# A change to a kernel

A Trainium2 kernel in Tile for eight cores. Each change is traced through the code before it is run; then its result is given, and at the end why.

## The inputs

From the reference program:

~~~python
D_MODEL = 2048
BATCH = 1
SEQ = 256
DEPTH = 2
CHUNK = 64
Q_BLOCK = 128
N_A = DEPTH // 2
N_B = DEPTH - N_A
PLE_DIM = 256
RMS_EPS = 1e-6
NEG_INF = -1e30
SB_HEAD_DIM = 128
SB_HEADS = D_MODEL // SB_HEAD_DIM
SB_WIDTH = SB_HEADS * SB_HEAD_DIM
QK_NOPE_DIM = 128
QK_ROPE_DIM = 64
V_HEAD_DIM = 128
MLA_HEADS = D_MODEL // V_HEAD_DIM
Q_LORA_RANK = D_MODEL // 4
KV_LORA_RANK = D_MODEL // 4
MLA_WIDTH = MLA_HEADS * V_HEAD_DIM
QK_HEAD_DIM = QK_NOPE_DIM + QK_ROPE_DIM
ROPE_THETA = 10000.0
DEPTH_2 = 1
MIX_WIDTH = D_MODEL
ATTN_WIDTH = MIX_WIDTH // 2
CONV_WIDTH = MIX_WIDTH - ATTN_WIDTH
N_HEADS = 8
HEAD_DIM = ATTN_WIDTH // N_HEADS
QK_DIM = HEAD_DIM // 2
CONV_K = 3
D_FF = ((8 * D_MODEL + 3 * 256 - 1) // (3 * 256)) * 256
N_BUCKETS = 32
MAX_DISTANCE = 128
NORM_EPS = 1e-6
SUBLN_EPS = 1e-5
IN_COLS = 3 * ATTN_WIDTH + 3 * CONV_WIDTH
_drawn_inputs = setup_float32
def setup_float32(seed=0):
    out = dict(first_inputs(seed))
    for name, value in second_inputs(seed + 1).items():
        if name != "x":
            out[name + "_2"] = value
    return out
def setup_float32(seed=0):
    import zlib
    import numpy as np
    out = dict(_drawn_inputs(seed))
    spreads = {}
    factors = {'lambda_q2_2': 8.0,
     'lambda_k2_2': 8.0,
     'subln_gain_2': 31.068,
     'conv_norm_gain_2': 22.538,
     'norm_ffn_post_2': 2.675,
     'lambda_q1_2': 64.0,
     'lambda_k1_2': 8.0}
    for name, (base, spread) in spreads.items():
        noise = np.random.default_rng([zlib.crc32(name.encode()), seed]).standard_normal(out[name].shape)
        drawn = base * np.exp(spread * noise) if base else spread * noise
        out[name] = __import__('jax').numpy.asarray(drawn.astype(out[name].dtype))
    for name, factor in factors.items():
        out[name] = (out[name] * factor).astype(out[name].dtype)
    return out
def setup_inputs():
    return {k: jnp.asarray(v).astype(jnp.bfloat16) for k, v in setup_float32(0).items()}
~~~

## The kernel

This version passes the check below. Parts that the changes do not touch are left out, as marked.

~~~python
import math
import ml_dtypes
import numpy as np
import concourse.bass as bass
from concourse import mybir
BF = mybir.dt.bfloat16
F32 = mybir.dt.float32
ALU = mybir.AluOpType
ACT = mybir.ActivationFunctionType
AX = mybir.AxisListType
ALL8 = ("core_a", "core_b", "hbm")
GROUPS = [list(range(8))]
NEG = -1e30
D = 2048
T = 256
EPS = 1e-6
def input_shard_spec():
    c3 = (None, None, ALL8)
    return {
        "norm_post": (None, ALL8),
        "w_out_a": c3,
        "w_uq": c3,
# ... lines 23 to 36 left out
def bucket(n):
    if n < 16:
        return n
    v = 16 + int(math.log(n / 16.0) / math.log(8.0) * 16 + 1e-9)
    return min(v, 31)
# ... lines 42 to 67 left out
    def __init__(self, tc, engine):
        self.tc, self.engine = tc, engine
    def __getattr__(self, name):
        call = getattr(self.engine, name)
        def ordered(*args, **how):
            return self.tc.keep_in_program_order(call(*args, **how))
        return ordered
class PoolOrder:
    def __init__(self, tc):
        self.tc, self.last = tc, None
    def run(self, call, ins=lambda r: r):
        if self.last is None:
            r = call()
        else:
            with self.tc.issue_after(self.last.ins):
                r = call()
        self.last = ins(r)
        return r
    def tensor_tensor(self, *args):
        return self.run(lambda: self.tc.nc.gpsimd.tensor_tensor(*args))
class Exchange:
    def __init__(self, tc, outs, sems, pool):
        self.pool = pool
        self.ctx = tc.collective(replica_groups=GROUPS, shared_outs=outs, sems=sems)
        self.cc = self.ctx.__enter__()
        self.n = 0
    def send(self, dst, src, **how):
        sem = self.cc.sems[self.n]
        self.n += 1
        inc = self.pool.run(lambda: self.cc.remote_dma_broadcast_einops(dst, src, remote_sem=sem, **how), lambda _: self.cc.last_trigger)
        self.cc.wait_inc(sem, inc, acquire=[dst])
    def close(self):
        self.ctx.__exit__(None, None, None)
def kernel(tc, ins, outs):
    from contextlib import ExitStack
    with ExitStack() as es:
        body(tc, tc.nc, ins, outs, es)
HALF = "R p f -> S p R f"
ROW = "R p f -> S (R p) f"
def body(tc, nc, ins, outs, es):
    G, SY = nc.gpsimd, nc.sync
    V, S, PE = [InOrder(tc, e) for e in (nc.vector, nc.scalar, nc.tensor)]
    PO = PoolOrder(tc)
    def load(out, in_, **how):
        tc.keep_in_program_order(SY.dma_start(out=out, in_=in_, **how))
    cst = es.enter_context(tc.sbuf_pool(name="cst", bufs=1))
# ... lines 114 to 119 left out
    def ps(shape=(128, 256), dt=F32):
        return psp.tile(list(shape), dt, tag="ps", name="ps")
    def t1k(dt=F32, tag="t1k", bufs=8):
        return tmp.tile([128, 256], dt, tag=tag, name=tag, bufs=bufs)
    def b1k(tag, bufs=3):
        return t1k(BF, tag, bufs)
# ... lines 126 to 132 left out
    def vec(ap):
        return ap.rearrange("(c p) -> c p", p=128)
    def wview(ap):
        return ap.rearrange("(c p) n -> p c n", p=128)
    xr = wp.tile([128, 2, D], BF, tag="w", name="xr")
    xv = ins["x"][0].rearrange("(b p) n -> p b n", p=128)
    def load_x(eng, i):
        return eng.dma_start(out=xr[:, :, i * 512:(i + 1) * 512], in_=xv[:, :, i * 512:(i + 1) * 512])
    idt = cst.tile([128, 128], BF, name="idt")
    gra = cst.tile([16, 128], BF, name="gra")
    G.dma_start(out=gra[:], in_=vec(ins["norm_pre"][0]))
# ... lines 144 to 154 left out
    def wtile(name):
        return wp.tile([128, 16, 256], BF, tag="w", name=name)
    def load_cols(name, view, n=8):
        t = wtile(name)
        step = 16 // n
        for i in range(n):
            load(out=t[:, i * step:(i + 1) * step, :], in_=view[:, i * step:(i + 1) * step, :])
        return t
    wia = wview(ins["w_in_a"][0])
    def load_a(name, o):
        return load_cols(name, wia[:, :, bass.ds(pid * 256 + o * D, 256)], 4)
    wk, wq = load_a("wk", 1), load_a("wq", 0)
    cb = cst.tile([128, 6, 128], BF, name="cb")
    cbv = cb_d[:, :].rearrange("p (k n) -> p k n", n=128)
    load(out=cb[:, 0:2], in_=cbv[:, 0:2])
    neg_u, mask_a, mask_b, anti, dup64, same32b = [cb[:, i, :] for i in range(6)]
    wg, wv = load_a("wg", 3), load_a("wv", 2)
    off = {}
    nrow = 0
    wz = cst.tile([128, 256], BF, name="wz")
    V.memset(wz[:], 0.0)
    gr = cst.tile([128, 128], BF, name="gr")
    V.memset(gr[:], 0.0)
    def rows(name, ap, n, eng=G):
        nonlocal nrow
        eng.dma_start(out=gr[nrow:nrow + n, :], in_=ap)
        off[name] = nrow
        nrow += n
# ... lines 183 to 196 left out
    ptt = cst.tile([128, 2], F32, name="ptt")
    load(out=ptt[:], in_=pt_d[bass.ds(pid, 1), :, :].rearrange("o p k -> (o p) k"))
    sel = cst.tile([8, 256], BF, name="sel")
    G.dma_start(out=sel[:], in_=sel_d[:, :])
    selq, selkv = sel[:, 0:128], sel[:, 128:256]
    lamr = act.tile([128, 4, 64], BF, name="lamr")
    for i, nm in enumerate(("lambda_q1_2", "lambda_k1_2", "lambda_q2_2", "lambda_k2_2")):
        G.dma_start(out=lamr[:, i, :], in_=ins[nm][0].partition_broadcast(128))
    oh = act.tile([32, 384], BF, name="oh")
    G.dma_start(out=oh[:], in_=oh_d[:, :])
    rb = act.tile([32, 1], BF, name="rb")
    G.dma_start(out=rb[:], in_=ins["rel_bias_2"][:, :])
    xo = act.tile([128, 2, 256], BF, name="xo")
    load(out=xo[:], in_=ins["x"][0].rearrange("(b p) n -> p b n", p=128)[:, :, bass.ds(pid * 256, 256)])
    pr = act.tile([128, 2, 2, 256], BF, name="pr")
    load(out=pr[:], in_=ins["p"][:, 0].rearrange("d (b p) n -> p d b n", p=128))
    wpp = act.tile([128, 2, 2, 256], BF, name="wpp")
    load(out=wpp[:], in_=ins["w_ple_proj"][:, :, :].rearrange("d (c p) n -> p d c n", p=128))
    woa = load_cols("woa", wview(ins["w_out_a"][0]))
    wpg0 = load_cols("wpg0", wview(ins["w_ple_gate"][0]))
    LNQ_A, LNQ_B, LNQ_2 = -0.5 * math.log(128.0), -0.5 * math.log(192.0), -0.5 * math.log(64.0)
    cs = cst.tile([128, 8], F32, name="cs")
    for i, val in enumerate((EPS, 1e-5, LNQ_A, LNQ_B, LNQ_2)):
        V.memset(cs[:, i:i + 1], val)
    ones = cst.tile([128, 128], BF, name="ones")
    V.memset(ones[:], 1.0)
    neg_1 = cst.tile([128, 128], BF, name="neg_1")
    V.memset(neg_1[:], -1.0)
    ones128 = cst.tile([128, 128], BF, name="ones128")
    V.memset(ones128[:], 1.0 / 128)
    sel2048 = cst.tile([8, 128], BF, name="sel2048")
    V.memset(sel2048[:], 1.0 / 2048)
    sel1024 = cst.tile([8, 128], BF, name="sel1024")
    V.memset(sel1024[:], 1.0 / 1024)
    identf = cst.tile([128, 128], F32, name="identf")
    V.tensor_copy(identf[:], ident)
    def rsqrt(dst, src, scale=1.0, eps=0, ln_scale=None, power=-0.5):
        t = tmp.tile(list(src.shape), F32, tag="ln%d" % src.shape[-1], name="ln", bufs=3)
        S.activation(t[:], src, ACT.Ln, bias=cs[0:src.shape[0], eps:eps + 1], scale=scale)
        bias = 0.0 if ln_scale is None else cs[0:src.shape[0], ln_scale:ln_scale + 1]
        S.activation(dst, t[:], ACT.Exp, scale=power, bias=bias)
        return t
    def rsqrt0(dst, src):
        t = tmp.tile(list(src.shape), F32, tag="ln%d" % src.shape[-1], name="ln", bufs=3)
        S.activation(t[:], src, ACT.Ln)
        S.activation(dst, t[:], ACT.Exp, scale=-0.5)
        return t
    EXP_LN, EXP_TANH = "natural_log_exp_and_others", "exp_and_others"
    def sigmoid(dst, src):
        t = t1k(F32, "sgm", 3)
        n = src.shape[0]
        S.activation(t[0:n, :], src, ACT.Exp, scale=-1.0)
        S.activation(t[0:n, :], t[0:n, :], ACT.Ln, bias=1.0)
        S.activation(dst, t[0:n, :], ACT.Exp, scale=-1.0)
    scr = cst.tile([128, 16], BF, name="scr")
    ngate = 0
    def gate(ap):
        nonlocal ngate
        load(out=scr[0:1, ngate:ngate + 1], in_=ap)
        ngate += 1
    wrm = psw.tile([128, 512], F32, name="wrm")
    def warm(n):
        for _ in range(n):
            PE.matmul(wrm[:, 0:256], lhsT=wz[:, 0:128], rhs=wz[:], start=True, stop=True)
    xT = agp.tile([128, 16, 256], BF, tag="ag", name="xT")
    xg = agp.tile([128, 16, 256], BF, tag="ag", name="xg")
    ssq8 = act.tile([128, 2, 4], F32, name="ssq8")
    ssq = act.tile([128, 2], F32, name="ssq")
    junk = agp.tile([128, 2, 512], BF, tag="ag", name="junk")
    gpre0 = cst.tile([128, 16], F32, name="gpre0")
    warm(11)
    def transpose_x(q):
        pt = ps((128, 4, 256), BF)
        for c in range(4):
            for b in range(2):
                PE.transpose(pt[:, c, b * 128:(b + 1) * 128], xr[:, b, (4 * q + c) * 128:(4 * q + c + 1) * 128], ident)
        return pt
    def take_x(q, pt):
        if q == 1:
            for c in range(4):
                S.activation(xg[:, 4 * q + c, :], pt[:, c, :], ACT.Identity, scale=gpre0[:, 4 * q + c:4 * q + c + 1])
        else:
            V.tensor_tensor(xg[:, 4 * q:4 * q + 4, :], pt[:], gpre0[:, 4 * q:4 * q + 4].unsqueeze(2).to_broadcast([128, 4, 256]), ALU.mult)
        for b in range(2):
            S.activation(junk[:, b, :], xr[:, b, q * 512:(q + 1) * 512], ACT.Square, accum_out=ssq8[:, b, q:q + 1])
    def k_part(q):
        for h in range(2):
            for c in range(4 * q, 4 * q + 4):
                PE.matmul(pks[h][:], lhsT=wk[:, c, h * 128:(h + 1) * 128], rhs=xg[:, c, :], start=c == 0, stop=c == 15)
# ... lines 286 to 298 left out
    rt_a = act.tile([128, 2], F32, name="rt_a")
# ... lines 300 to 303 left out
    def mm(p, lhsTs, rhss, start=True, stop=True):
        n = len(lhsTs)
        for i in range(n):
            PE.matmul(p, lhsT=lhsTs[i], rhs=rhss[i], start=start and i == 0, stop=stop and i == n - 1)
    def cols(w, m, n=128):
        return [w[:, c, m * 128:m * 128 + n] for c in range(16)]
# ... lines 310 to 315 left out
    r_a = act.tile([128, 256], F32, name="r_a", tag="rx", bufs=2)
    V.tensor_copy(r_a[:], prb[:])
    rq_a = act.tile([128, 256], F32, name="rq_a", tag="rx", bufs=2)
    V.tensor_scalar(rq_a[:], prb[:], 128.0 ** -0.5, None, ALU.mult)
    mm(pqs[1][:], cols(wq, 1), xgs)
    kT = act.tile([128, 2, 256], BF, name="kT", tag="bk")
    qT = act.tile([128, 2, 256], BF, name="qT", tag="bq")
# ... lines 323 to 326 left out
    r_ah = act.tile([128, 256], F32, name="r_ah", tag="rr", bufs=4)
    V.tensor_scalar(r_ah[:], r_a[:], 0.5, None, ALU.mult)
    zs, wts = [], []
    def z_scores(h):
        z = ps((128, 384))
        PE.matmul(z[:, 0:256], lhsT=kT[:, h, 0:128], rhs=qT[:, h, :], start=True, stop=False, skip_group_check=True)
        PE.matmul(z[:, 0:128], lhsT=ident, rhs=mask_a, start=False, stop=True, skip_group_check=True)
        PE.matmul(z[:, 256:384], lhsT=kT[:, h, 128:256], rhs=qT[:, h, 128:256], start=False, stop=False, skip_group_check=True)
        PE.matmul(z[:, 256:384], lhsT=ident, rhs=mask_a, start=False, stop=True, skip_group_check=True)
        na = tmp.tile([128, 384], F32, tag="na", name="na")
        S.activation(na[:], z[:], ACT.Abs)
        S.activation(na[:], na[:], ACT.Exp, scale=-1.0)
        S.activation(na[:], na[:], ACT.Ln, bias=1.0)
        sp = tmp.tile([128, 384], BF, tag="sp", name="sp")
        V.scalar_tensor_tensor(sp[:], z[:], 0.0, na[:], ALU.max, ALU.add)
        zs.append((z, sp))
    def weights(h):
        z, sp = zs[h]
        PE.matmul(z[:, 0:256], lhsT=neg_u, rhs=sp[:, 0:256], start=False, stop=False, skip_group_check=True)
        PE.matmul(z[:, 128:256], lhsT=neg_1[:], rhs=sp[:, 256:384], start=False, stop=True, skip_group_check=True)
        PE.matmul(z[:, 256:384], lhsT=neg_u, rhs=sp[:, 256:384], start=False, stop=True, skip_group_check=True)
        wT = tmp.tile([128, 384], BF, tag="wT", name="wT")
        S.activation(wT[:], z[:], ACT.Exp)
        wts.append(wT)
    vA = act.tile([128, 2, 256], BF, name="vA", tag="bv")
    def v_a(b):
        p = ps()
        mm(p[:], [xg[:, c, b * 128:(b + 1) * 128] for c in range(16)], [wv[:, c, :] for c in range(16)])
        S.activation(vA[:, b, :], p[:], ACT.Identity, scale=rt_a[:, b:b + 1])
    gss = [t1k(), t1k()]
    sgs = [t1k(), t1k()]
    def silu_tanh(m, p):
        V.tensor_tensor(gss[m][:], p[:], r_ah[:], ALU.mult)
        S.activation(sgs[m][:], gss[m][:], ACT.Tanh)
    def silu_mult(m):
        V.scalar_tensor_tensor(sgs[m][:], sgs[m][:], 1.0, gss[m][:], ALU.add, ALU.mult)
# ... lines 363 to 374 left out
    gn = cst.tile([128, 128], F32, name="gn")
    V.tensor_copy(gn[:], wrm[:, 256:384])
    silu_mult(0)
    def gain(name, n=1, i=0):
        return gn[:, off[name] + i:off[name] + i + n]
    def pv_out(p, v, w, h0, n=128):
        PE.matmul(p[:, 0:256], lhsT=v[:, 0, h0:h0 + n], rhs=w[:, 0:256], start=True, stop=False, skip_group_check=True)
        PE.matmul(p[:, 128:256], lhsT=v[:, 1, h0:h0 + n], rhs=w[:, 256:384], start=False, stop=True, skip_group_check=True)
    def ag_tile(name):
        return agp.tile([128, 2, 8, 256], BF, tag="ag", name=name)
    def st_tile(name):
        return act.tile([8, 256], BF, name=name, tag="st", bufs=2)
# ... lines 387 to 390 left out
    x_own = act.tile([128, 2, 256], F32, name="x_own", tag="res", bufs=2)
    S.copy(x_own[:], pxo[:])
    def ple_transpose(d, copy=True):
        pT = act.tile([128, 2, 256], BF, name=f"pT{d}", tag="pT")
        pp = ps((128, 2, 256), BF)
        for c in range(2):
            for b in range(2):
                PE.transpose(pp[:, c, b * 128:(b + 1) * 128], pr[:, d, b, c * 128:(c + 1) * 128], ident)
        if copy:
            S.copy(pT[:], pp[:])
        return pT, pp
    oAll = ag_tile("oAll")
    ex = Exchange(tc, [oAll[:]], 2, PO)
    oA = act.tile([128, 2, 256], BF, name="oA", tag="bo")
# ... lines 405 to 419 left out
    wc = wp.tile([128, 16, 128], BF, tag="w", name="wc")
    wcv = (wview(ins["w_in_b"][0]), wview(ins["w_dkv"][:, :]))
    for src, cond in zip(wcv, (low, high)):
        for i in range(4):
            load(out=wc[:, 4 * i:4 * i + 4], in_=src[:, 4 * i:4 * i + 4, bass.ds(pid4 * 128, 128)], cond=cond)
    load(out=cb[:, 2:6], in_=cbv[:, 2:6])
    gb = cst.tile([128, 6, 16], BF, name="gb")
    gC = cst.tile([128, 1], F32, name="gC")
    gmix = cst.tile([128, 2], F32, name="gmix")
    gsub = cst.tile([128, 1], F32, name="gsub")
    nlam = act.tile([128, 1], F32, name="nlam")
    def gain_constants():
        tg = tmp.tile([128, 16], F32, tag="tg", name="tg")
        V.tensor_scalar(tg[:], gain("pre1", 16), ptt[:, 0:1], None, ALU.mult)
        V.scalar_tensor_tensor(gb[:, 0], gain("kvn", 16), ptt[:, 1:2], tg[:], ALU.mult, ALU.add)
        for i, nm in enumerate(("kvn", "pre1", "mixpre", "ffnpre")):
            V.tensor_copy(gb[:, 1 + i], gain(nm, 16))
        V.tensor_scalar(gC[:], gain("qln"), ptt[:, 0:1], None, ALU.mult)
        V.scalar_tensor_tensor(gC[:], gain("kvln"), ptt[:, 1:2], gC[:], ALU.mult, ALU.add)
        V.tensor_tensor(gmix[:], gain("mixpost", 2), gain("ffnown", 2), ALU.mult)
        V.tensor_scalar(gsub[:], gain("subln"), 0.8, None, ALU.mult)
    dcw = cst.tile([128, 3, 128], BF, name="dcw")
    def lambda_constant():
        for k in range(3):
            V.tensor_scalar(dcw[:, k], ident, gain("convw", 1, k), None, ALU.mult)
        lam = act.tile([128, 2], F32, name="lam")
        lp = tmp.tile([128, 2, 64], F32, tag="lp", name="lp", bufs=1)
        V.tensor_tensor(lp[:], lamr[:, 0:4:2, :], lamr[:, 1:4:2, :], ALU.mult)
        V.tensor_reduce(lam[:], lp[:], AX.X, ALU.add)
        S.activation(lam[:], lam[:], ACT.Exp)
        V.tensor_tensor(nlam[:], lam[:, 1:2], lam[:, 0:1], ALU.subtract)
        V.tensor_scalar(nlam[:], nlam[:], -0.2, None, ALU.add)
    def scale_w(w, i, n, eng=V):
        eng.tensor_tensor(w, w, gb[:, i].unsqueeze(2).to_broadcast([128, 16, n]), ALU.mult)
    def chunks(allt, j):
        return [allt[:, j, rr, :] for rr in range(8)]
    def wcols(w, j, m, n=128):
        return [w[:, 2 * rr + j, m * 128:m * 128 + n] for rr in range(8)]
    def ple_proj(d, pT):
        hp = act.tile([128, 2, 256], F32, name=f"hpp{d}", tag="hpp", bufs=2)
        for m in range(2):
            p = ps()
            mm(p[:], [wpp[:, d, c, m * 128:(m + 1) * 128] for c in range(2)], [pT[:, c, :] for c in range(2)])
            S.activation(hp[:, m], p[:], ACT.Copy, scale=0.5)
        return hp
    def pre_gate_parts(y, wpg, rhss, m):
        p = []
        def first():
            p.append(ps())
            mm(p[0][:], cols(wpg, m)[0:8], rhss[0:8], stop=False)
        def second():
            mm(p[0][:], cols(wpg, m)[8:16], rhss[8:16], start=False)
            S.copy(y[:, m], p[0][:])
        return first, second
    S.preload_act_table_set(EXP_LN)
    ypre = act.tile([128, 2, 256], F32, name="ypre0", tag="ypre")
# ... lines 476 to 479 left out
    def row_mm(sqs):
        p = ps((1, 256))
        for i, sq in enumerate(sqs):
            PE.matmul(p[:], lhsT=ones[:, 0:1], rhs=sq, start=i == 0, stop=i == len(sqs) - 1)
        return p
    def row_stat(sqs, name):
        p = row_mm(sqs)
        row = act.tile([1, 256], BF, name=name, tag="row", bufs=2)
        S.copy(row[:], p[:])
        return row
    def sum_bc(st, sel_):
        p = ps()
        PE.matmul(p[:], lhsT=sel_, rhs=st[:], start=True, stop=True)
        return p
    def rbc_of(st, sel_, name, ln_scale=None):
        p = sum_bc(st, sel_)
        r = act.tile([128, 256], F32, name=name, tag="rr", bufs=4)
        t = rsqrt(r[:], p[:], ln_scale=ln_scale)
        return r, t
    def rtok_of(st, sel_, name):
        p = ps((128, 2))
        for b in range(2):
            PE.matmul(p[:, b:b + 1], lhsT=st[:, b * 128:(b + 1) * 128], rhs=sel_[:, 0:1], start=True, stop=True)
        r = act.tile([128, 2], F32, name=name)
        rsqrt(r[:], p[:])
        return r
    def out_proj(oall, wo, post, tagname, fill):
        goAll = ag_tile(tagname + "go")
        st = st_tile(tagname + "st1")
        ex = Exchange(tc, [goAll[:], st[:]], 3, PO)
        p = [ps(), ps()]
        for m in range(2):
            mm(p[m][:], wcols(wo, 0, m), chunks(oall, 0), stop=False)
        go = act.tile([128, 2, 256], BF, name="go", tag="go")
        sqs = []
        for m in range(2):
            mm(p[m][:], wcols(wo, 1, m), chunks(oall, 1), start=False)
            sq = b1k("sq")
            V.tensor_scalar(go[:, m, :], p[m][:], gain(post, 1, m), None, ALU.mult)
            ex.send(goAll[:, m], go[:, m], repeat=HALF)
            S.activation(sq[:], p[m][:], ACT.Square)
            sqs.append(sq[:])
        fill(0)
        row = row_stat(sqs, tagname + "row1")
        ex.send(st[:], row[:], repeat=ROW)
        ex.close()
        fill(1)
        return go, goAll, st, sqs[1]
    def gate_stage(go, goAll, st, wpg, ypre, hp, x_in, tagname, fill):
        xAll = ag_tile(tagname + "xAll")
        st2 = st_tile(tagname + "st2")
        ex = Exchange(tc, [xAll[:], st2[:]], 3, PO)
        py = [ps(), ps()]
        mm(py[0][:], wcols(wpg, 0, 0), chunks(goAll, 0), stop=False)
        mm(py[1][:], wcols(wpg, 0, 1)[0:4], chunks(goAll, 0)[0:4], stop=False)
        psum = sum_bc(st, sel2048[:])
        mm(py[0][:], wcols(wpg, 1, 0), chunks(goAll, 1), start=False)
        mm(py[1][:], wcols(wpg, 0, 1)[4:8], chunks(goAll, 0)[4:8], start=False, stop=False)
        mm(py[1][:], wcols(wpg, 1, 1), chunks(goAll, 1), start=False)
        r = act.tile([128, 256], F32, name=tagname + "r1", tag="rr", bufs=4)
        rsqrt(r[:], psum[:])
        S.preload_act_table_set(EXP_TANH)
        xb = act.tile([128, 2, 256], BF, name=tagname + "xb", tag="xb")
        xn = act.tile([128, 2, 256], F32, name=tagname + "xn", tag="res", bufs=2)
        sqs = []
        x1 = [t1k(F32, "x1", 2) for _ in range(2)]
        for m in range(2):
            PO.tensor_tensor(x1[m][:], go[:, m], r[:], ALU.mult)
            PO.tensor_tensor(x1[m][:], x1[m][:], x_in[:, m], ALU.add)
        t, sig = [t1k(), t1k()], [t1k(), t1k()]
        def gate_in(m, step):
            if step == 0:
                V.tensor_tensor(t[m][:], py[m][:], r[:], ALU.mult)
            else:
                V.tensor_tensor(t[m][:], t[m][:], ypre[:, m], ALU.add)
                S.activation(sig[m][:], t[m][:], ACT.Tanh, scale=0.5)
        def gate_out(m, step):
            if step == 0:
                V.scalar_tensor_tensor(t[m][:], sig[m][:], 1.0, hp[:, m], ALU.add, ALU.mult)
            else:
                V.tensor_tensor(xb[:, m], t[m][:], x1[m][:], ALU.add)
                ex.send(xAll[:, m], xb[:, m], repeat=HALF)
        gate_in(0, 0)
        gate_in(0, 1)
        gate_out(0, 0)
        gate_in(1, 0)
        gate_out(0, 1)
        gate_in(1, 1)
        fill(0)
        gate_out(1, 0)
        gate_out(1, 1)
        for m in range(2):
            sq = b1k("sq")
            S.activation(sq[:], xb[:, m], ACT.Square)
            sqs.append(sq[:])
            if m == 0:
                fill(1)
        row = row_stat(sqs, tagname + "row2")
        ex.send(st2[:], row[:], repeat=ROW)
        ex.close()
        for m in range(2):
            V.tensor_tensor(xn[:, m], t[m][:], x1[m][:], ALU.add)
        S.preload_act_table_set(EXP_LN)
        fill(2)
        return xn, xAll, st2, sqs[1]
    bm = act.tile([128, 256], BF, name="bm")
    rv = act.tile([1, 384], BF, name="rv")
    V.memset(rv[:, 256:384], NEG)
    rv_d = nc.dram_tensor("rv_scratch", [1, 384], BF)
    def rel_bias():
        pb = ps((1, 384))
        PE.matmul(pb[:], lhsT=rb[:], rhs=oh[:], start=True, stop=True)
        S.copy(rv[:, 0:256], pb[:, 0:256])
        S.dma_start(out=rv_d[:, :], in_=rv[:])
    def rel_bias_back():
        row = rv_d[:, :]
        S.dma_start(out=bm[:], in_=bass.AP(row.tensor, row.offset, [[1, 128], [1, 256]]))
    def fill_a(part):
        if part == 0:
            pre_a[0][1]()
        else:
            pre_a[1][0]()
            pre_a[1][1]()
            lambda_constant()
            for lo, eng in ((0, V), (8, PO)):
                eng.tensor_tensor(wc[:, lo:lo + 8], wc[:, lo:lo + 8], gb[:, 0, lo:lo + 8].unsqueeze(2).to_broadcast([128, 8, 128]), ALU.mult)
# ... lines 606 to 609 left out
    wkr = wp.tile([128, 16, 128], BF, tag="w", name="wkr")
    for i in range(4):
        load(out=wkr[:, 4 * i:4 * i + 4, 0:64], in_=wview(ins["w_dkv"][:, :])[:, 4 * i:4 * i + 4, 512:576])
    wuq = act.tile([128, 4, 2, 192], BF, name="wuq", tag="wuq")
    for i in range(4):
        load(out=wuq[:, i], in_=ins["w_uq"][0][i * 128:(i + 1) * 128, :].rearrange("p (h n) -> p h n", h=2))
    cf = cst.tile([128, 512], F32, name="cf")
    cos_t, sin_t = cf[:, 0:256], cf[:, 256:512]
    wqr = act.tile([128, 4, 2, 128], BF, name="wqr")
    wuk = act.tile([128, 4, 256], BF, name="wuk", tag="wuk")
    wuv = act.tile([128, 4, 256], BF, name="wuv", tag="wuv")
# ... lines 621 to 624 left out
    def load2(blocks, lo=0, hi=4):
        for b in blocks:
            for i in range(lo, hi):
                load(out=w2[b // 2][:, 4 * i:4 * i + 4, (b % 2) * 128:(b % 2) * 128 + 128], in_=win2[:, 4 * i:4 * i + 4, bass.ds(pid * 128 + b * 1024, 128)])
    def scale2(b, eng=V, lo=0, n=16):
        w = w2[b // 2][:, lo:lo + n, (b % 2) * 128:(b % 2) * 128 + 128]
        eng.tensor_tensor(w, w, gb[:, 3, lo:lo + n].unsqueeze(2).to_broadcast([128, n, 128]), ALU.mult)
    def fill_ga(part):
        if part == 0:
            hps.extend(ple_transpose(1, False))
            warm(25)
        elif part == 1:
            S.copy(hps[2][:], hps[3][:])
        else:
            hps[1] = ple_proj(1, hps[2])
            rel_bias()
# ... lines 641 to 650 left out
    gate(row2[0:1, 0:1])
    load(out=cf[:], in_=cf_d[:, :])
    load(out=wuk[:], in_=wview(ins["w_uk"][:, :]))
    load(out=wuv[:], in_=wview(ins["w_uv"][:, :]))
    def load_w(t, src, n=8):
        step = 16 // n
        for i in range(n):
            load(out=t[:, i * step:(i + 1) * step, :], in_=wview(src)[:, i * step:(i + 1) * step, :])
    cAll = agp.tile([128, 8, 256], BF, tag="ag", name="cAll")
    st3 = st_tile("st3")
# ... lines 661 to 665 left out
    ub = act.tile([128, 256], BF, name="ub")
# ... lines 667 to 675 left out
    ms = act.tile([1, 256], F32, name="ms")
# ... lines 677 to 680 left out
    row3 = act.tile([1, 256], BF, name="row3", tag="row", bufs=2)
    V.tensor_tensor(row3[:], psq[:], ms[:], ALU.add)
    ex.send(st3[:], row3[:], repeat=ROW)
    r2 = act.tile([128, 256], F32, name="r2", tag="rr", bufs=4)
# ... lines 685 to 690 left out
    scale_w(wgb[:, :, 128:256], 2, 128, PO)
    scale2(0, PO)
    csk = act.tile([128, 256], F32, name="csk")
    V.tensor_tensor(csk[0:64, :], cos_t[0:64, :], r2[0:64, :], ALU.mult)
    V.tensor_tensor(csk[64:128, :], sin_t[64:128, :], r2[64:128, :], ALU.mult)
    sgB = act.tile([128, 2, 256], F32, name="sgB")
# ... lines 697 to 701 left out
        mm(pqr[k][:], [wqr[:, c, k, :] for c in range(4)], [cAll[:, c, :] for c in range(4)])
    prkv = sum_bc(st3, selkv)
    prt = ps((128, 4))
    for i, b in enumerate((1, 0)):
        PE.matmul(prt[:, i:i + 1], lhsT=st3[:, b * 128:(b + 1) * 128], rhs=selq[:, 0:1], start=True, stop=True)
    for b in range(2):
        PE.matmul(prt[:, 2 + b:3 + b], lhsT=st3[:, b * 128:(b + 1) * 128], rhs=selkv[:, 0:1], start=True, stop=True)
    qa, qb = t1k(), t1k()
    V.tensor_tensor(qa[:], pqr[0][:], cos_t, ALU.mult)
    V.tensor_tensor(qb[:], pqr[1][:], sin_t, ALU.mult)
    qr = act.tile([128, 256], BF, name="qr")
    V.tensor_tensor(qr[:], qa[:], qb[:], ALU.add)
    rkv = act.tile([128, 256], F32, name="rkv", tag="rr", bufs=4)
    rsqrt0(rkv[:], prkv[:])
    rtk = act.tile([128, 4], F32, name="rtk")
    lnt = rsqrt0(rtk[:], prt[:])
    rq_t = act.tile([128, 2], F32, name="rq_t")
    S.activation(rq_t[:], lnt[:, 0:2], ACT.Exp, scale=-0.5, bias=cs[:, 3:4])
    r2h = act.tile([128, 256], F32, name="r2h", tag="rx", bufs=2)
    V.tensor_scalar(r2h[:], r2[:], 0.5, None, ALU.mult)
    pk = [ps(), ps()]
    kn = act.tile([128, 2, 256], BF, name="kn", tag="bk")
    for h in range(2):
        mm(pk[h][:], [wuk[:, c, h * 128:(h + 1) * 128] for c in range(4)], [cAll[:, 4 + c, :] for c in range(4)])
        V.tensor_tensor(kn[:, h], pk[h][:], rkv[:], ALU.mult)
    pkd = ps()
    PE.matmul(pkd[:], lhsT=dup64, rhs=kab[:], start=True, stop=True)
    kr = act.tile([128, 256], BF, name="kr")
    S.copy(kr[:], pkd[:])
    pq = [ps(), ps()]
    qn = act.tile([128, 2, 256], BF, name="qn", tag="bq")
    for h in range(2):
        mm(pq[h][:], [wuq[:, c, h, 0:128] for c in range(4)], [cAll[:, c, :] for c in range(4)])
        S.copy(qn[:, h], pq[h][:])
    def softmax_rows(s, scale=None):
        mx = tmp.tile([128, 2], F32, tag="mx", name="mx", bufs=4)
        V.reduce_max(mx[:, 0:1], s[:, 0:256], AX.X, negate=True)
        V.reduce_max(mx[:, 1:2], s[:, 256:384], AX.X, negate=True)
        if scale is not None:
            V.tensor_tensor(mx[:], mx[:], scale, ALU.mult)
        e = tmp.tile([128, 384], F32, tag="na", name="e")
        sm = tmp.tile([128, 2], F32, tag="sm", name="sm", bufs=4)
        for i, (lo, hi) in enumerate(((0, 256), (256, 384))):
            S.activation(e[:, lo:hi], s[:, lo:hi], ACT.Exp, bias=mx[:, i:i + 1], scale=1.0 if scale is None else scale[:, i:i + 1], accum_out=sm[:, i:i + 1])
        return e, sm
    def transpose_w(w):
        p = ps((128, 384), BF)
        PE.transpose(p[:, 0:128], w[:, 256:384], ident)
        PE.transpose(p[:, 128:256], w[:, 0:128], ident)
        PE.transpose(p[:, 256:384], w[:, 128:256], ident)
        wT = tmp.tile([128, 384], BF, tag="wT", name="wT")
        V.tensor_copy(wT[:], p[:])
        return wT
    S.preload_act_table_set(EXP_TANH)
    scs = []
    for h in range(2):
        s = ps((128, 384))
        scs.append(s)
        hs = slice(h * 64, h * 64 + 64)
        PE.matmul(s[:, 0:256], lhsT=qn[:, h, 128:256], rhs=kn[:, h, :], start=True, stop=False, skip_group_check=True)
        PE.matmul(s[:, 0:256], lhsT=qr[hs, 128:256], rhs=kr[hs, :], start=False, stop=False, skip_group_check=True)
        PE.matmul(s[:, 128:256], lhsT=ident, rhs=mask_b, start=False, stop=True, skip_group_check=True)
        PE.matmul(s[:, 256:384], lhsT=qn[:, h, 0:128], rhs=kn[:, h, 0:128], start=True, stop=False, skip_group_check=True)
        PE.matmul(s[:, 256:384], lhsT=qr[hs, 0:128], rhs=kr[hs, 0:128], start=False, stop=False, skip_group_check=True)
        PE.matmul(s[:, 256:384], lhsT=ident, rhs=mask_b, start=False, stop=True, skip_group_check=True)
    ess = [softmax_rows(s, rq_t[:]) for s in scs]
    oBall = ag_tile("oBall")
    ex = Exchange(tc, [oBall[:]], 2, PO)
    oB = act.tile([128, 2, 256], BF, name="oB", tag="bo")
    vB = act.tile([128, 2, 256], BF, name="vB", tag="bv")
    pbs, wTs = [None] * 2, [None] * 2
    def probs(h):
        e, sm = ess[h]
        pbs[h] = tmp.tile([128, 384], BF, tag="pb", name="pb")
        V.reciprocal(sm[:], sm[:])
        V.tensor_scalar(pbs[h][:, 0:256], e[:, 0:256], sm[:, 0:1], None, ALU.mult)
        V.tensor_scalar(pbs[h][:, 256:384], e[:, 256:384], sm[:, 1:2], None, ALU.mult)
    def silu_b(m, p):
        V.tensor_tensor(gB[m][:], p[:], r2h[:], ALU.mult)
        S.activation(sgB[:, m], gB[m][:], ACT.Tanh)
    def silu_b_end(m):
        V.scalar_tensor_tensor(sgB[:, m], sgB[:, m], 1.0, gB[m][:], ALU.add, ALU.mult)
    probs(0)
    mm(pg0[:], cols(wgb, 0)[6:16], x2s[6:16], start=False)
    silu_b(0, pg0)
    pg1 = ps()
    mm(pg1[:], cols(wgb, 1)[0:8], x2s[0:8], stop=False)
    for b in range(2):
        p = ps()
        mm(p[:], [cAll[:, 4 + c, b * 128:(b + 1) * 128] for c in range(4)], [wuv[:, c, :] for c in range(4)])
        S.activation(vB[:, b, :], p[:], ACT.Identity, scale=rtk[:, 2 + b:3 + b])
    probs(1)
    for h in range(2):
        wTs[h] = transpose_w(pbs[h])
    silu_b_end(0)
    mm(pg1[:], cols(wgb, 1)[8:11], x2s[8:11], start=False, stop=False)
    pos = [ps(), ps()]
    for h in range(2):
        pv_out(pos[h], vB, wTs[h], h * 128)
    mm(pg1[:], cols(wgb, 1)[11:16], x2s[11:16], start=False)
    for h in range(2):
        if h == 1:
            silu_b(1, pg1)
            silu_b_end(1)
        V.tensor_tensor(oB[:, h, :], pos[h][:], sgB[:, h], ALU.mult)
        ex.send(oBall[:, h], oB[:, h], repeat=HALF)
    ex.close()
    ypre1 = act.tile([128, 2, 256], F32, name="ypre1", tag="ypre")
    S.preload_act_table_set(EXP_LN)
    rel_bias_back()
    gate(oB[0:1, 1, 0:1])
    load2((1,), 0, 3)
    pre_b = [pre_gate_parts(ypre1, wpg1, x2s, m) for m in range(2)]
    pre_b[0][0]()
    def fill_b(part):
        if part == 0:
            pre_b[0][1]()
        elif part == 1:
            pre_b[1][0]()
            pre_b[1][1]()
    go, goAll, st, row = out_proj(oBall, wob, "post1", "b", fill_b)
    gate(row[0:1, 0:1])
    load2((1,), 3)
    load2((4,))
    def fill_gb(part):
        if part == 0:
            warm(27)
        elif part == 2:
            scale2(1)
            scale2(4)
            warm(4)
    x4, x4All, st4, row4 = gate_stage(go, goAll, st, wpg1, ypre1, hpp1, x2, "b", fill_gb)
    gate(row4[0:1, 0:1])
    load2((2, 5, 3))
    wo2 = load_cols("wo2", wview(ins["w_out_2"][0]))
    wgf, wuf = [None] * 3, [None] * 3
    vgf, vuf = wview(ins["w_gate_2"][0]), wview(ins["w_up_2"][0])
    def ffn_w(dst, nm, g, v, n=256, lo=0, hi=8):
        if dst[g] is None:
            dst[g] = wtile(f"{nm}{g}")
        for i in range(lo, hi):
            load(out=dst[g][:, 2 * i:2 * i + 2, 0:n], in_=v[:, 2 * i:2 * i + 2, g * 256:g * 256 + n])
    ffn_w(wgf, "wgf", 0, vgf, 256, 0, 4)
    def early_parts(w, name):
        y = act.tile([128, 256], F32, name=name)
        xs = [x4fAll[:, c % 2, c // 2, :] for c in range(16)]
        p = []
        def first():
            p.append(ps())
            mm(p[0][:], cols(w, 0)[0:8], xs[0:8], stop=False)
        def second():
            mm(p[0][:], cols(w, 0)[8:16], xs[8:16], start=False)
            S.copy(y[:], p[0][:])
            return y
        return first, second
    def xj(w, k):
        return [[w[:, 2 * rr + j, k * 128:(k + 1) * 128] for rr in range(8)] for j in range(2)]
    def proj2(k):
        p = ps()
        for j in range(2):
            mm(p[:], xj(w2[k // 2], k % 2)[j], chunks(x4All, j), start=j == 0, stop=j == 1)
        return p
    pq2, pk2 = ps(), ps()
    for p_, k in ((pq2, 0), (pk2, 1)):
        mm(p_[:], xj(w2[0], k)[0], chunks(x4All, 0), stop=False)
    psum4 = sum_bc(st4, sel2048[:])
    r4 = act.tile([128, 256], F32, name="r4", tag="rr", bufs=4)
    ln4 = rsqrt(r4[:], psum4[:])
    r4s = act.tile([128, 256], F32, name="r4s", tag="rx", bufs=2)
    S.activation(r4s[:], ln4[:], ACT.Exp, scale=-0.5, bias=cs[:, 4:5])
    r4q = act.tile([128, 256], F32, name="r4q")
    S.activation(r4q[:], ln4[:], ACT.Exp, scale=-1.0)
    r4_t = rtok_of(st4, sel2048[:], "r4_t")
    x4fAll = ag_tile("x4fAll")
    for j in range(2):
        gj = gb[:, 4].rearrange("p (r j) -> p j r", j=2)[:, j].unsqueeze(2).to_broadcast([128, 8, 256])
        PO.tensor_tensor(x4fAll[:, j], x4All[:, j], gj, ALU.mult)
    scale2(5, PO)
    scale2(3, PO, 8, 8)
    for p_, k in ((pk2, 1), (pq2, 0)):
        mm(p_[:], xj(w2[0], k)[1], chunks(x4All, 1), start=False)
    k2 = act.tile([128, 256], BF, name="k2")
    V.tensor_tensor(k2[:], pk2[:], r4[:], ALU.mult)
    q2 = act.tile([128, 256], BF, name="q2")
    V.tensor_tensor(q2[:], pq2[:], r4s[:], ALU.mult)
    scale2(2, V, 0, 8)
    pv2 = ps((128, 2, 128))
    v2 = act.tile([128, 2, 128], BF, name="v2")
    def v_2(b):
        mm(pv2[:, b, :], [x4All[:, c % 2, c // 2, b * 128:(b + 1) * 128] for c in range(16)], [w2[1][:, c, 0:128] for c in range(16)])
    x4s = [x4All[:, c % 2, c // 2, :] for c in range(16)]
    pgc, phc, pgb = ps(), ps(), ps()
    def proj(p, b, lo, hi):
        mm(p[:], [w2[b // 2][:, c, (b % 2) * 128:(b % 2) * 128 + 128] for c in range(lo, hi)], x4s[lo:hi], start=lo == 0, stop=hi == 16)
    proj(pgc, 4, 0, 4)
    scs = []
    for k in range(2):
        s = ps((128, 384))
        scs.append(s)
        hs = slice(k * 64, k * 64 + 64)
        PE.matmul(s[:, 0:256], lhsT=q2[hs, 128:256], rhs=k2[hs, :], start=True, stop=False, skip_group_check=True)
        PE.matmul(s[:, 0:256], lhsT=anti, rhs=bm[:], start=False, stop=True, skip_group_check=True)
        PE.matmul(s[:, 256:384], lhsT=q2[hs, 0:128], rhs=k2[hs, 0:128], start=True, stop=False, skip_group_check=True)
        PE.matmul(s[:, 256:384], lhsT=anti, rhs=bm[:, 128:256], start=False, stop=True, skip_group_check=True)
    es_ = [softmax_rows(s) for s in scs]
    scale2(2, V, 8, 8)
    proj(pgc, 4, 4, 16)
    for b in range(2):
        v_2(b)
    for b in range(2):
        S.activation(v2[:, b, :], pv2[:, b, :], ACT.Identity, scale=r4_t[:, b:b + 1])
    (e0, s0), (e1, s1) = es_
    V.reciprocal(s0[:], s0[:])
    V.reciprocal(s1[:], s1[:])
    V.tensor_scalar(s1[:], s1[:], nlam[:], None, ALU.mult)
    wd = tmp.tile([128, 384], BF, tag="pb", name="wd")
    for lo, hi, j in ((256, 384, 1), (0, 256, 0)):
        V.tensor_scalar(e1[:, lo:hi], e1[:, lo:hi], s1[:, j:j + 1], None, ALU.mult)
        V.scalar_tensor_tensor(wd[:, lo:hi], e0[:, lo:hi], s0[:, j:j + 1], e1[:, lo:hi], ALU.mult, ALU.add)
    wT = transpose_w(wd)
    tgc = t1k()
    V.tensor_tensor(tgc[:], pgc[:], r4q[:], ALU.mult)
    scale2(3, V, 0, 8)
    proj(phc, 5, 0, 5)
    po = ps()
    pv_out(po, v2, wT, 0)
    proj(phc, 5, 5, 12)
    asq = b1k("sq")
    S.activation(asq[:], po[:], ACT.Square)
    pas = ps()
    PE.matmul(pas[:], lhsT=ones128[:], rhs=asq[:], start=True, stop=True)
    proj(phc, 5, 12, 16)
    proj(pgb, 3, 0, 8)
    pcv = ps()
    hh = act.tile([128, 258], BF, name="hh")
    V.memset(hh[:, 0:2], 0.0)
    V.tensor_tensor(hh[:, 2:258], phc[:], tgc[:], ALU.mult)
    for k in range(3):
        PE.matmul(pcv[:], lhsT=dcw[:, k], rhs=hh[:, k:k + 256], start=k == 0, stop=k == 2)
    proj(pgb, 3, 8, 16)
    acAll = ag_tile("acAll")
    st5 = st_tile("st5")
    ex = Exchange(tc, [acAll[:], st5[:]], 3, PO)
    ac = act.tile([128, 2, 256], BF, name="ac", tag="bo")
    ra = t1k()
    rsqrt(ra[:], pas[:], 1.0, 1)
    V.scalar_tensor_tensor(ac[:, 0, :], po[:], gsub[:], ra[:], ALU.mult, ALU.mult)
    ex.send(acAll[:, 0], ac[:, 0], repeat=HALF)
    cv = t1k()
    V.tensor_tensor(cv[:], pcv[:], r4[:], ALU.mult)
    V.scalar_tensor_tensor(ac[:, 1, :], pgb[:], gain("convg"), cv[:], ALU.mult, ALU.mult)
    ex.send(acAll[:, 1], ac[:, 1], repeat=HALF)
    cg = t1k()
    V.tensor_tensor(cg[:], pgb[:], cv[:], ALU.mult)
    csq = b1k("sq")
    S.activation(csq[:], cg[:], ACT.Square)
    fT = act.tile([128, 6, 256], BF, name="fT", tag="wuq")
    early_g = early_parts(wgf[0], "y4g")
    early_g[0]()
    row5 = row_stat([csq[:]], "row5")
    ex.send(st5[:], row5[:], repeat=ROW)
    ex.close()
    gate(csq[0:1, 0:1])
    ffn_w(wgf, "wgf", 0, vgf, 256, 4)
    ffn_w(wuf, "wuf", 0, vuf, 256, 0, 4)
    mAll = ag_tile("mAll")
    st6 = st_tile("st6")
    ex = Exchange(tc, [mAll[:], st6[:]], 3, PO)
    pa = [ps(), ps()]
    for m in range(2):
        mm(pa[m][:], [wo2[:, c, m * 128:(m + 1) * 128] for c in range(8)], chunks(acAll, 0))
    pc2 = [ps(), ps()]
    conv_w = [[wo2[:, 8 + c, m * 128:(m + 1) * 128] for c in range(8)] for m in range(2)]
    mm(pc2[0][:], conv_w[0][0:5], chunks(acAll, 1)[0:5], stop=False)
    psum5 = sum_bc(st5, sel1024[:])
    mm(pc2[0][:], conv_w[0][5:8], chunks(acAll, 1)[5:8], start=False)
    mm(pc2[1][:], conv_w[1], chunks(acAll, 1))
    rc = act.tile([128, 256], F32, name="rc", tag="rr", bufs=4)
    rsqrt(rc[:], psum5[:])
    mb = act.tile([128, 2, 256], BF, name="mb", tag="mb")
    mix = act.tile([128, 2, 256], F32, name="mix")
    tcs, tgs = [t1k(), t1k()], [t1k(), t1k()]
    sqs = []
    for m in range(2):
        V.tensor_scalar(tgs[m][:], pa[m][:], gmix[:, m:m + 1], None, ALU.mult)
    for m in range(2):
        V.tensor_tensor(tcs[m][:], pc2[m][:], rc[:], ALU.mult)
        V.scalar_tensor_tensor(mb[:, m], tcs[m][:], gmix[:, m:m + 1], tgs[m][:], ALU.mult, ALU.add)
        ex.send(mAll[:, m], mb[:, m], repeat=HALF)
        V.tensor_tensor(mix[:, m], pa[m][:], tcs[m][:], ALU.add)
        sq = b1k("sq")
        S.activation(sq[:], mix[:, m], ACT.Square)
        sqs.append(sq[:])
    early_u = early_parts(wuf[0], "y4u")
    y4g = early_g[1]()
    row6 = row_stat(sqs, "row6")
    early_u[0]()
    ex.send(st6[:], row6[:], repeat=ROW)
    ex.close()
    gate(sqs[1][0:1, 0:1])
    ffn_w(wuf, "wuf", 0, vuf, 256, 4)
    ffn_w(wgf, "wgf", 1, vgf)
    ffn_w(wuf, "wuf", 1, vuf)
    ffn_w(wgf, "wgf", 2, vgf, 192)
    for i in range(4):
        load(out=wgf[2][:, 4 * i:4 * i + 4, 192:256], in_=vuf[:, 4 * i:4 * i + 4, 640:704])
    ffn_w(wuf, "wuf", 2, vuf, 128)
    pmg, pmu = ps(), ps()
    def m_part(p_, w_, j, lo, hi):
        mm(p_[:], [w_[:, 2 * rr + j, 0:128] for rr in range(lo, hi)], chunks(mAll, j)[lo:hi], start=j == 0 and lo == 0, stop=j == 1 and hi == 8)
    m_part(pmg, wgf[0], 0, 0, 8)
    m_part(pmu, wuf[0], 0, 0, 3)
    psum6 = sum_bc(st6, sel2048[:])
    m_part(pmu, wuf[0], 0, 3, 8)
    m_part(pmg, wgf[0], 1, 0, 8)
    m_part(pmu, wuf[0], 1, 0, 8)
    y4u = early_u[1]()
    r6b = act.tile([128, 256], BF, name="r6b")
    ln6 = rsqrt(r6b[:], psum6[:])
    r6 = act.tile([128, 256], F32, name="r6", tag="rr", bufs=4)
    S.activation(r6[:], ln6[:], ACT.Exp, scale=-0.5)
    x5g = ag_tile("x5g")
    for lo, n, eng in ((0, 1, V), (6, 2, PO), (1, 1, V), (2, 2, V), (4, 2, V)):
        r6q = r6b[:].unsqueeze(1).to_broadcast([128, n, 256])
        for j in range(2):
            eng.tensor_tensor(x5g[:, j, lo:lo + n], mAll[:, j, lo:lo + n], r6q, ALU.mult)
        for j in range(2):
            eng.tensor_tensor(x5g[:, j, lo:lo + n], x5g[:, j, lo:lo + n], x4fAll[:, j, lo:lo + n], ALU.add)
    st7 = st_tile("st7")
    x5t = act.tile([128, 8, 2, 32], F32, name="x5t", tag="wuv")
    ex = Exchange(tc, [st7[:], x5t[:]], 2, PO)
    x5 = act.tile([128, 2, 256], F32, name="x5", tag="res", bufs=2)
    sqs = []
    for m in range(2):
        V.scalar_tensor_tensor(x5[:, m, :], mix[:, m, :], gain("mixpost", 1, m), r6[:], ALU.mult, ALU.mult)
        V.tensor_tensor(x5[:, m], x5[:, m], x4[:, m], ALU.add)
        sq = b1k("sq")
        S.activation(sq[:], x5[:, m], ACT.Square)
        sqs.append(sq[:])
    def xk(c):
        return x5g[:, c % 2, c // 2, :]
    def unit(w, lo):
        p = ps()
        for c in range(16):
            PE.matmul(p[:], lhsT=w[:, c, lo:lo + 128], rhs=xk(c), start=c == 0, stop=c == 15)
        return p
    def gate_of(p):
        h = t1k()
        V.tensor_tensor(h[:], p[:], r5[:], ALU.mult)
        th = t1k()
        sigmoid(th[:], h[:])
        V.tensor_tensor(h[:], h[:], r5[:], ALU.mult)
        return h, th
    def glu(k, g, up):
        h, th = g
        V.tensor_tensor(h[:], h[:], th[:], ALU.mult)
        V.tensor_tensor(fT[:, k, :], up[:], h[:], ALU.mult)
    pg1, pu1 = ps(), ps()
    for c in range(16):
        for p_, w_ in ((pg1, wgf[0]), (pu1, wuf[0])):
            PE.matmul(p_[:], lhsT=w_[:, c, 128:256], rhs=xk(c), start=c == 0, stop=c == 15)
    hg, hu = y4g, y4u
    for y_, p_ in ((y4g, pmg), (y4u, pmu)):
        t_ = t1k()
        V.tensor_tensor(t_[:], p_[:], r6[:], ALU.mult)
        V.tensor_tensor(y_[:], y_[:], t_[:], ALU.add)
    row7 = row_stat(sqs, "row7")
    ex.send(st7[:], row7[:], repeat=ROW)
    ex.send(x5t[:], x5[:].rearrange("p j (s t) -> p j s t", s=8), rearrange="R p j S t -> S p R j t")
    ex.close()
    gate(row7[0:1, 0:1])
    wd_ = []
    wdn = ins["w_down_2"][0]
    for k in range(3):
        t = wp.tile([128, 2, D], BF, tag="w", name=f"wd{k}")
        for j in range(2):
            kk = 2 * k + j
            n = 128 if kk < 5 else 64
            for i in range(2):
                load(out=t[0:n, j, i * 1024:(i + 1) * 1024], in_=wdn[kk * 128:kk * 128 + n, i * 1024:(i + 1) * 1024])
        wd_.append(t)
    gfb = act.tile([128, 512], BF, name="gfb")
    for i in range(4):
        load(out=gfb[i * 32:(i + 1) * 32, :], in_=ins["norm_ffn_post_2"][0][i * 512:(i + 1) * 512].partition_broadcast(32))
    pg2 = unit(wgf[1], 0)
    psum7 = sum_bc(st7, sel2048[:])
    r5 = act.tile([128, 256], F32, name="r5", tag="rr", bufs=4)
    rsqrt(r5[:], psum7[:])
    g0 = gate_of(hg)
    g1 = gate_of(pg1)
    pu2 = unit(wuf[1], 0)
    glu(0, g0, hu)
    g2 = gate_of(pg2)
    glu(1, g1, pu1)
    pg3 = unit(wgf[1], 128)
    x5p = act.tile([128, 2, 2, 4, 32], F32, name="x5p", tag="wuk")
    for e in range(2):
        for j in range(2):
            S.copy(x5p[:, e, j], x5t[:].rearrange("p (c e) j t -> p e j c t", e=2)[:, e, j])
    glu(2, g2, pu2)
    g3 = gate_of(pg3)
    pu3 = unit(wuf[1], 128)
    ptl = unit(wgf[2], 128)
    glu(3, g3, pu3)
    gh5, u5 = t1k(), t1k()
    V.tensor_tensor(gh5[0:64, :], ptl[0:64, :], r5[0:64, :], ALU.mult)
    S.copy(u5[0:64, :], ptl[64:128, :])
    th5 = t1k()
    sigmoid(th5[0:64, :], gh5[0:64, :])
    V.tensor_tensor(u5[0:64, :], u5[0:64, :], r5[0:64, :], ALU.mult)
    V.tensor_tensor(u5[0:64, :], u5[0:64, :], gh5[0:64, :], ALU.mult)
    pg4 = unit(wgf[2], 0)
    g4 = gate_of(pg4)
    V.tensor_tensor(fT[0:64, 5, :], th5[0:64, :], u5[0:64, :], ALU.mult)
    x5T = act.tile([128, 512], F32, name="x5T", tag="hpp", bufs=2)
    px = ps((128, 512))
    for g in range(4):
        PE.transpose(px[:, g * 128:(g + 1) * 128], x5p[:, g // 2, g % 2].rearrange("p c t -> p (c t)"), identf[:])
    S.copy(x5T[:], px[:])
    same32 = cst.tile([128, 128], F32, name="same32")
    S.copy(same32[:], same32b)
    pu4 = unit(wuf[2], 0)
    glu(4, g4, pu4)
    snd = agp.tile([128, 4, 8, 4, 32], BF, tag="ag", name="snd")
    rcv = agp.tile([128, 4, 8, 4, 32], BF, tag="ag", name="rcv")
    ex = Exchange(tc, [rcv[:]], 4, PO)
    fgT = act.tile([128, 512], F32, name="fgT")
    part = act.tile([128, 4], F32, name="part")
    fsq = b1k("sq")
    def total(q):
        p = ps((128, 128))
        for rr in range(8):
            PE.matmul(p[:], lhsT=rcv[:, q, rr].rearrange("p m t -> p (m t)"), rhs=ident, start=rr == 0, stop=rr == 7)
        S.activation(fsq[:, 0:128], p[:], ACT.Square, accum_out=part[:, q:q + 1])
        V.tensor_tensor(fgT[:, q * 128:(q + 1) * 128], p[:], gfb[:, q * 128:(q + 1) * 128], ALU.mult)
    for q in range(4):
        pds = [ps((128, 2, 256)), ps((128, 2, 256))]
        for ks in ((0, 1, 2, 3, 5), (4,)) if q == 0 else ((0, 1, 2, 3, 5, 4),):
            for i in range(4):
                mo = 4 * i + q
                for k in ks:
                    PE.matmul(pds[i // 2][:, i % 2, :], lhsT=wd_[k // 2][0:128 if k < 5 else 64, k % 2, mo * 128:(mo + 1) * 128], rhs=fT[0:128 if k < 5 else 64, k, :], start=k == 0 and i % 2 == 0, stop=k == 4 and i % 2 == 1, skip_group_check=True)
        for i in range(2):
            dst = snd[:, q, :, 2 * i:2 * i + 2, :].rearrange("p s m t -> p m s t")
            src = pds[i][:].rearrange("p m (s t) -> p m s t", s=8)
            if i == 0:
                V.tensor_copy(dst, src)
            else:
                S.copy(dst, src)
        ex.send(rcv[:, q], snd[:, q], rearrange="R p S m t -> S p R m t")
        if q >= 2:
            total(q - 2)
    ex.close()
    total(2)
    pfs = ps((128, 1))
    for q in range(4):
        if q == 3:
            total(3)
        PE.matmul(pfs[:], lhsT=same32[:], rhs=part[:, q:q + 1], start=q == 0, stop=q == 3)
    fs = act.tile([128, 1], F32, name="fs")
    rsqrt(fs[:], pfs[:])
    oT = act.tile([128, 2, 256], BF, name="oT")
    fin = ag_tile("fin")
    ex = Exchange(tc, [fin[:]], 2, PO)
    for hf in range(2):
        hs = slice(hf * 256, hf * 256 + 256)
        V.scalar_tensor_tensor(oT[:, hf], fgT[:, hs], fs[:], x5T[:, hs], ALU.mult, ALU.add)
        ex.send(fin[:, hf], oT[:, hf], repeat=HALF)
    ex.close()
    ov = outs[0][0].rearrange("(r t) (c h n) -> h c t r n", t=32, c=4, h=2)
    for hf in range(2):
        for c in range(4):
            (nc.sync if c % 2 == 0 else S).dma_start(out=ov[hf, c], in_=fin[c * 32:(c + 1) * 32, hf])
~~~

## The check

Each version is built for the chip and then run in the instruction-level simulator with its race detector on. The run must end, and the outputs must be finite and agree with the reference within bounds. A version can fail by a data race, a semaphore race, a deadlock, NaN or inf, wrong values, a read of memory that it has not written, or a refusal by the build. The simulator fills memory that was never written with NaN and refuses most reads of bytes that still belong to an earlier tile. Tile gives a tile its slot at its first write; tiles of one tag take their slots in the order in which the code first writes them, while other ready work may be reordered; a deadlock over slots is found when the kernel is built. The race detector takes semaphore waits and drains, with what follows from them, as order. Queue order serves between TensorE's matmuls and transposes, except in the row-tile case below; on another engine it does not order a compute instruction's write after an earlier compute instruction's read, whatever the distance. It also counts as data races, when nothing orders them, two engines on one PSUM bank and 32-partition quadrant, reads included; two matmuls from different row tiles of one tiling mode into one bank and quadrant; and two Pool instructions in which different Q7 cores both read or both write the same 16 partitions, the cores being counted from each operand's start partition. A wait on an engine's compute instruction covers its earlier compute instructions. Most reads of SBUF or PSUM bytes last written under another tensor's name are refused, padding included.

## Change 1, to the kernel above

~~~diff
--- before.py
+++ after.py
@@ -813,11 +813,13 @@
     load2((1,), 0, 3)
     pre_b = [pre_gate_parts(ypre1, wpg1, x2s, m) for m in range(2)]
     pre_b[0][0]()
+    pre_b[0][1]()
     def fill_b(part):
         if part == 0:
-            pre_b[0][1]()
+            pre_b[1][0]()
         elif part == 1:
-            pre_b[1][0]()
+            scale2(1, V, 0, 12)
+            scale2(1, V, 12, 4)
             pre_b[1][1]()
     go, goAll, st, row = out_proj(oBall, wob, "post1", "b", fill_b)
     gate(row[0:1, 0:1])
@@ -827,9 +829,8 @@
         if part == 0:
             warm(27)
         elif part == 2:
-            scale2(1)
             scale2(4)
-            warm(4)
+            warm(2)
     x4, x4All, st4, row4 = gate_stage(go, goAll, st, wpg1, ypre1, hpp1, x2, "b", fill_gb)
     gate(row4[0:1, 0:1])
     load2((2, 5, 3))
@@ -956,6 +957,7 @@
     csq = b1k("sq")
     S.activation(csq[:], cg[:], ACT.Square)
     fT = act.tile([128, 6, 256], BF, name="fT", tag="wuq")
+    G.memset(fT[64:128, 5, :], 0.0)
     early_g = early_parts(wgf[0], "y4g")
     early_g[0]()
     row5 = row_stat([csq[:]], "row5")
@@ -1009,17 +1011,17 @@
     pmg, pmu = ps(), ps()
     def m_part(p_, w_, j, lo, hi):
         mm(p_[:], [w_[:, 2 * rr + j, 0:128] for rr in range(lo, hi)], chunks(mAll, j)[lo:hi], start=j == 0 and lo == 0, stop=j == 1 and hi == 8)
-    m_part(pmg, wgf[0], 0, 0, 8)
-    m_part(pmu, wuf[0], 0, 0, 3)
+    m_part(pmg, wgf[0], 0, 0, 6)
     psum6 = sum_bc(st6, sel2048[:])
-    m_part(pmu, wuf[0], 0, 3, 8)
+    m_part(pmg, wgf[0], 0, 6, 8)
+    m_part(pmu, wuf[0], 0, 0, 8)
     m_part(pmg, wgf[0], 1, 0, 8)
     m_part(pmu, wuf[0], 1, 0, 8)
-    y4u = early_u[1]()
     r6b = act.tile([128, 256], BF, name="r6b")
     ln6 = rsqrt(r6b[:], psum6[:])
     r6 = act.tile([128, 256], F32, name="r6", tag="rr", bufs=4)
     S.activation(r6[:], ln6[:], ACT.Exp, scale=-0.5)
+    y4u = early_u[1]()
     x5g = ag_tile("x5g")
     for lo, n, eng in ((0, 1, V), (6, 2, PO), (1, 1, V), (2, 2, V), (4, 2, V)):
         r6q = r6b[:].unsqueeze(1).to_broadcast([128, n, 256])
@@ -1080,6 +1082,7 @@
             for i in range(2):
                 load(out=t[0:n, j, i * 1024:(i + 1) * 1024], in_=wdn[kk * 128:kk * 128 + n, i * 1024:(i + 1) * 1024])
         wd_.append(t)
+    load(out=wd_[2][64:128, 1, :], in_=wdn[0:64, :])
     gfb = act.tile([128, 512], BF, name="gfb")
     for i in range(4):
         load(out=gfb[i * 32:(i + 1) * 32, :], in_=ins["norm_ffn_post_2"][0][i * 512:(i + 1) * 512].partition_broadcast(32))
@@ -1140,7 +1143,7 @@
             for i in range(4):
                 mo = 4 * i + q
                 for k in ks:
-                    PE.matmul(pds[i // 2][:, i % 2, :], lhsT=wd_[k // 2][0:128 if k < 5 else 64, k % 2, mo * 128:(mo + 1) * 128], rhs=fT[0:128 if k < 5 else 64, k, :], start=k == 0 and i % 2 == 0, stop=k == 4 and i % 2 == 1, skip_group_check=True)
+                    PE.matmul(pds[i // 2][:, i % 2, :], lhsT=wd_[k // 2][:, k % 2, mo * 128:(mo + 1) * 128], rhs=fT[:, k, :], start=k == 0 and i % 2 == 0, stop=k == 4 and i % 2 == 1, skip_group_check=True)
         for i in range(2):
             dst = snd[:, q, :, 2 * i:2 * i + 2, :].rearrange("p s m t -> p m s t")
             src = pds[i][:].rearrange("p m (s t) -> p m s t", s=8)
~~~

### Trace

1. Hunks in order.
 - (a) `pre_b[0][1]()` moves ahead of `out_proj`. `fill_b(0)` now runs `pre_b[1][0]()`, and `fill_b(1)` runs `scale2(1, V, 0, 12)`, `scale2(1, V, 12, 4)` and `pre_b[1][1]()`. Touched: "ps" slots, `ypre1`, `w2[0][:, :, 128:256]`.
 - (b) `fill_gb(2)` loses `scale2(1)`, and `warm(4)` becomes `warm(2)`.
 - (c) `G.memset(fT[64:128, 5, :], 0.0)` is added (tag "wuq").
 - (d) The `m_part` calls are split differently, and `early_u[1]()` moves after the `r6` activation.
 - (e) A load of `wd_[2][64:128, 1, :]` from `wdn[0:64, :]` is added (tag "w").
 - (f) The down-projection matmuls use 128 rows for every k.

2. Hunk (a), the gate parts. `first` for m=0 writes one "ps" tile with chunks 0 to 7, `start` true at i=0 and `stop=False`. `second` adds chunks 8 to 15 and `S.copy(y[:, m], p[0][:])` reads it. Running `second` earlier keeps the group order and frees that slot sooner. For m=1, `first` now comes in `fill_b(0)`, ahead of `row_stat`, and `second` comes in `fill_b(1)`, after it. Could the held slot block `row_stat`? Live at that point are `p[0]`, `p[1]`, the m=1 tile and the row tile. `p[0]` and `p[1]` are released by their `tensor_scalar` and Square reads, already issued earlier in program order and needing nothing later. The m=1 tile closes without needing a slot. No cycle arises from these lines, although the pool's `bufs` is not printed.

3. Hunk (a), the scale calls. By hand, `scale2(b=1, V, lo, n)` takes `w2[1 // 2] = w2[0]`, rows `lo:lo+n`, columns `(1 % 2)*128 = 128` to 256, and does `eng.tensor_tensor(w, w, ...)` in place. So it reads those bytes before it writes them.
 - `scale2(1, V, 0, 12)` reads chunks 0 to 11.
 - `scale2(1, V, 12, 4)` reads chunks 12 to 15.
 
 Who writes them first? `load2((1,), 0, 3)` runs i=0, 1, 2, with destination `4*i:4*i+4`: chunks 0:4, 4:8 and 8:12. It stands before `out_proj`. The first scale is therefore covered, and Tile orders V behind those DMAs by the recorded write-then-read.

4. Chunks 12 to 15. Their load is i=3, and the printed line for it is `load2((1,), 3)`, which runs `range(3, 4)`. It stands after `go, goAll, st, row = out_proj(oBall, wob, "post1", "b", fill_b)` and `gate(row[0:1, 0:1])`. `fill_b(1)` is called inside `out_proj`, directly after `ex.close()`. In program order the sequence is: load of chunks 0 to 11, `out_proj` with both scale calls, return, gate, load of chunks 12 to 15. Can Tile delay the scale until after the load? Dependencies are recorded as instructions are traced. The scale comes first, so the later load is a write after it and must wait for it, which fixes the wrong order.

5. Could other lines have written those bytes under `w2[0]`? Block 0 uses columns 0:128 of `w2[0]`, and blocks 2 to 5 go to `w2[1]` and `w2[2]`. The definition of `w2` and the early block-0 load lie in lines left out. No printed line writes chunks 12:16, columns 128:256, sooner, and the printed split `0, 3` followed by `3` divides block 1 into exactly these two loads. Under the tag "w" the slot previously held another weight tile, whose bytes, if not that of fresh memory, remain there. The `tensor_tensor` input of `scale2(1, V, 12, 4)` therefore reads bytes that were never written under this tile's name. The simulator refuses such a read. This is a fault on every schedule.

6. The later consequence. `load2((1,), 3)` then overwrites chunks 12 to 15 with raw weights, and hunk (b) has removed the `scale2(1)` that followed the load. `proj2` is not needed to see it: `mm(p_[:], xj(w2[0], k)[0], ...)` with k=1 uses all even chunks, and the j=1 call all odd ones. So chunks 12 to 15 of the key projection would lack the `gb[:, 3]` gain. Wrong values would be possible, but only behind the refused read. The rest of (b), two fewer warm matmuls on `wz` into `wrm`, touches no result.

7. Hunk (c). `fT` gets its first write at the memset, earlier than before. Earlier readers of `wuq` (`pq` matmuls) stand far ahead, so the slot release does not wait on later work. SBUF destination, partitions 64 to 127, legal for Pool. `V.tensor_tensor(fT[0:64, 5, :], ...)` writes the other half. The Pool core numbering from start partition 64 differs from a full-height Pool write; whether left-out lines scale `wuq` on Pool is not printed.

8. Hunk (d). `m_part(pmg, wgf[0], 0, 0, 6)` has `start` true by j=0, lo=0. The 6:8 call has `start` false and no stop. The j=1 call with hi=8 stops. `pmu` runs 0:8 and then j=1. Every chunk is added once, and `psum6` has its own "ps" tile. `early_u[1]` closes a group opened by `early_u[0]` in its own tile, and `y4u` is first read at the later `y_` additions.

9. Hunks (e) and (f). `wd_[2]` is chunks k=4 and 5; j=1 had rows 0:64 loaded, and the new load fills 64:128 with 64×2048 finite weights. The matching `fT` rows are zero, so those products add 0. Operands now span 128 partitions on both sides, and each byte has a writer.

10. Weighing. The certain fault is `scale2(1, V, 12, 4)` reading chunks 12 to 15 before their load; it comes well before any output and ahead of the missing-gain error. Forecast: the run should be refused at that read. The remaining doubt is whether a left-out line loads those chunks earlier.

Verdict before the run: it reads memory that it has not written, or goes out of bounds (chance of passing: 3 in 100).

### Result

The version read memory that it had not written, or went out of bounds.

~~~text
concourse.bass_interp.WorkerFailure: Worker process crashed during simulation: 1 (exit code 1), 2 (exit code 1), 3 (exit code 1), 4 (exit code 1), 5 (exit code 1), 6 (exit code 1), 7 (exit code 1), 8 (exit code 1)
Worker 1 raised RuntimeError: Attempt to read data for sbuf tensor w2_0_702 (id: 92) accessed memory that's potentially conflicting with
- xr_115 (line 137, id: 6)
(The other workers' errors are in this exception's `raised`, and on stderr.)
~~~

## Trying a fix

Steps 4 and 5 found this: the message's `w2_0_702` is `w2[0]`, read by `scale2(1, V, 12, 4)` before `load2((1,), 3)`; `xr_115` names the older bytes there. The repair here puts that scale after the load and before the `pk2` matmuls, in `fill_gb(2)`.

~~~diff
--- before.py
+++ after.py
@@ -820,5 +820,4 @@
         elif part == 1:
             scale2(1, V, 0, 12)
-            scale2(1, V, 12, 4)
             pre_b[1][1]()
     go, goAll, st, row = out_proj(oBall, wob, "post1", "b", fill_b)
@@ -830,4 +829,5 @@
             warm(27)
         elif part == 2:
+            scale2(1, V, 12, 4)
             scale2(4)
             warm(2)
~~~

Chunks 0 to 11 are loaded before their early scale, and chunks 12 to 15 are now loaded before theirs; each gets the gain once, ahead of the `pk2` matmuls. The chief risk is one that the first fault hid: `G.memset(fT[64:128, 5, :], 0.0)` lets Q7 cores 0 to 3 write partitions 64 to 127, which full-height Pool writes give to cores 4 to 7, and no printed wait separates them. Chance of passing: 57 in 100.

The patched version passed the check.

The run confirms that scaling chunks 12 to 15 in `fill_gb(2)`, after their load, removes the refused read; the patched version was not run on a chip. It reported no race at the `fT` memset, the forecast's chief risk, but does not show what orders it. The patch cures the fault, giving up only the early scale of four chunks. Loading all four pieces of block 1 before `out_proj` could also mend it.

## Why change 1 failed

The deciding rule is the check's own: most reads of bytes that still belong to an earlier tile are refused, and this one was. Tile cannot mend the order, since it tracks dependencies in the order traced.

A chip would be harmed (not run): with no refusal, the load would overwrite the scaled chunks with raw weights, so the key projection would lack `gb[:, 3]` on four chunks. Before the change, one `scale2(1)` after both loads protected these lines.

The trace in hindsight. The forecast was right. Steps 3 and 4 decided it by splitting the load into chunks 0 to 11 and 12 to 15 and placing the second after `out_proj`.

Step 6 is right in "with k=1 uses all even chunks": `xj` indexes chunks `2 * rr + j`, and the columns from k*128 onward with k=1 are block 1. Its finding on the missing gain stands, and the patched version, scaling after the load, does not have it. Step 5 has a slip, which does not touch the forecast: it takes the remaining bytes for those of "another weight tile", while the message names `xr`, which holds the input `x`.

Step 5 left two doubts to unprinted lines: an earlier load of those chunks, and whose bytes remained there. The message and the passing patch settle both: no earlier load covered all that was read, and the bytes refused were those of `xr`. Steps 2 and 7 also rested on left-out lines; the patched version ran with no deadlock and no race reported.

To carry over. When a computation on a tile is moved earlier and its load is split in pieces, match each range it reads against the pieces issued before its new place, counting the calls made inside helper functions.
